# A change to a kernel

A Trainium2 kernel in raw Bass. Each change is traced through the code before it is run; then its result is given, and at the end why.

## The inputs

From the reference program:

~~~python
D_MODEL = 1024
BATCH = 1
SEQ = 256
DEPTH = 2
CHUNK = 64
RMS_EPS = 1e-6
DN_HEADS = 4
DN_DK = 128
DN_DV = 128
DN_CONV = 4
DN_QKV = 2 * DN_HEADS * DN_DK + DN_HEADS * DN_DV
DN_VAL = DN_HEADS * DN_DV
RET_HEADS = 4
RET_DK = 128
RET_DV = 128
RET_QK = RET_HEADS * RET_DK
RET_VAL = RET_HEADS * RET_DV
ROPE_BASE = 10000.0
GN_EPS = 1e-5
POOL_WINDOWS = (2, 4, 8, 16)
POOL_GROUPS = 4
POOL_GROUP = 128
POOL_WIDTH = POOL_GROUPS * POOL_GROUP
N_BRANCH = 3
D_FF = -(-8 * D_MODEL // (3 * 256)) * 256
IN_SIZES = (DN_QKV, DN_VAL, DN_HEADS, DN_HEADS, RET_QK, RET_QK, RET_VAL, RET_VAL, POOL_WIDTH, N_BRANCH * D_MODEL)
D_IN = sum(IN_SIZES)
HEAD_DIM = 64
ROPE_THETA = 10000.0
NORM_EPS = 1e-6
BLOCK = 128
A_HEADS = 6
IDX_HEADS = 8
IDX_DIM = 64
TOPK_MAX = 256
B_GROUPS = ((128, 1), (512, 4), (2048, 16))
B_HEADS_PER_GROUP = 4
B_HEADS = B_HEADS_PER_GROUP * len(B_GROUPS)
C_HEADS = 8
C_KV_HEADS = 2
C_WINDOW = 128
N_BRANCHES = 3
D_FF_2 = 4 * D_MODEL
def setup_inputs(seed=0):
    out = dict(first_inputs(seed))
    for name, value in second_inputs(seed + 1).items():
        if name != "x":
            out[name + "_2"] = value
    return out
def setup_inputs(seed=0):
    import zlib
    import numpy as np
    out = dict(_drawn_inputs(seed))
    spreads = {}
    factors = {'attn_norm_2': 3.274, 'idx_k_norm_2': 5.746, 'sinks_2': 8.0}
    for name, (base, spread) in spreads.items():
        noise = np.random.default_rng([zlib.crc32(name.encode()), seed]).standard_normal(out[name].shape)
        drawn = base * np.exp(spread * noise) if base else spread * noise
        out[name] = __import__('jax').numpy.asarray(drawn.astype(out[name].dtype))
    for name, factor in factors.items():
        out[name] = (out[name] * factor).astype(out[name].dtype)
    return out
~~~

## The kernel

This version passes the check below. Parts that the changes do not touch are left out, as marked.

~~~python
from contextlib import ExitStack
from itertools import chain
import numpy as np
import concourse.bass as bass
from concourse import mybir
F32 = mybir.dt.float32
F32R = mybir.dt.float32r
I32 = mybir.dt.int32
OP = mybir.AluOpType
AF = mybir.ActivationFunctionType
AX = mybir.AxisListType.X
P = 128
T = 256
D = 1024
DEPTH = 2
# ... lines 16 to 26 left out
    at = 0
# ... lines 28 to 49 left out
    def __init__(self, name, layer, ntile, nk, first, lead=False, tokens=False):
        self.name, self.layer, self.ntile, self.nk = name, layer, ntile, nk
        self.first, self.lead, self.tokens = first, lead, tokens
# ... lines 53 to 67 left out
    jobs, at = {}, [0]
    def add(name, layer, ntile, nk, ring=None, lead=False, tokens=False, chunks=None):
# ... lines 70 to 72 left out
        for m0 in range(0, ntile, 1 if tokens else 2):
# ... lines 74 to 78 left out
    for L in (0, 1):
# ... lines 80 to 95 left out
    for L in (2, 3):
# ... lines 97 to 113 left out
JOBS, NCHUNK = plan()
# ... lines 115 to 118 left out
        self.sem, self.value, self.n, self.counted = sem, {}, 0, False
    def up(self, *name, also=None):
        self.n += 1
        for key in (name, also):
            if key:
                assert self.value.setdefault(key, self.n) == self.n, key
        return self.sem, 1
    def now(self):
        assert self.n > 0
        return self.sem, self.n
    def at(self, *name):
        return self.sem, self.value[name] if self.counted else 1
# ... lines 131 to 138 left out
def wide(ap, axis, n):
    shape = list(ap.shape)
    shape.insert(axis, n)
    return ap.unsqueeze(axis).broadcast_to(shape)
def v3(t, n=T):
    return t[:, :].rearrange("p (m t) -> p m t", t=n)
def pair(t, j):
    return t[:, 512 * j:512 * j + 512]
def block(t, b):
    return t[:, 128 * b:128 * b + 128]
def rest(steps):
    for _ in steps:
        pass
# ... lines 152 to 161 left out
def after_step(steps, n, prepare):
    for i, s in enumerate(steps):
        yield s
        if i == n:
            prepare()
# ... lines 167 to 180 left out
STAGED = staged()
# ... lines 182 to 188 stand in the diff
ROPES += [(m, 2, "q2b") for m in range(11, 27, 2)]
def program(nc, ins, out):
    with ExitStack() as ctx:
        def sem(name):
            return ctx.enter_context(nc.semaphore(name))
        signals = []
        def signal(name):
            signals.append(Signal(sem(name)))
            return signals[-1]
        s_raw = [sem(f"raw{i}") for i in range(RAW)]
# ... lines 199 to 206 stand in the diff
        a_norm, v_norm, g_norm, e_norm = (signal(n) for n in ("norm_act", "norm_dve", "norm_pool", "norm_pe"))
        a_dn, v_dn, g_dn, e_dn = (signal(n) for n in ("delta_act", "delta_dve", "delta_pool", "delta_pe"))
        a_ret, v_ret, g_ret, e_ret = (signal(n) for n in ("ret_act", "ret_dve", "ret_pool", "ret_pe"))
        a_pool, g_pool, e_pool = (signal(n) for n in ("mean_act", "mean_pool", "mean_pe"))
        a_att, v_att, e_att = (signal(n) for n in ("att_act", "att_dve", "att_pe"))
        a_rope, v_rope, g_rope, e_rope = (signal(n) for n in ("rope_act", "rope_dve", "rope_pool", "rope_pe"))
        a_br, v_br, g_br = (signal(n) for n in ("branch_act", "branch_dve", "branch_pool"))
        a_ffn, v_ffn = signal("ffn_act"), signal("ffn_dve")
        at = [16640]
# ... lines 216 to 233 left out
        RSB = sb("RSB", [P, T])
# ... lines 235 to 239 left out
        def slot(i, n=1):
            return area[:, 1024 * i:1024 * (i + n)]
# ... lines 242 to 244 left out
        def C(name, table=CONST1):
            o, w = table[name]
            return cst[:, o:o + w]
        def C2(name):
            return C(name, CONST2)
        def Q(name, layer):
            first = layer < DEPTH
            o, w = (PAR1 if first else PAR2)[name]
            o += layer * N_PAR1 if first else DEPTH * N_PAR1 + (layer - DEPTH) * N_PAR2
            return par[:, o:o + w]
# ... lines 255 to 270 left out
        Z = slot(17)
        RQ, RK, RV, RG, PU = (slot(18 + i) for i in range(5))
        RQK = slot(18, 2)
        GT = slot(23, 2)
        XY = slot(12, 2)
        RF = slot(15)[:, 0:512]
        YY = slot(25, 2)
        OD = slot(27)
# ... lines 279 to 290 stand in the diff
        G_, GL = SM[:, 48:56], SM[:, 56:64]
# ... lines 292 to 295 left out
        QF = slot(0, 7)
        VT = slot(7, 2)
        LG = [slot(9, 3)[:, 1536 * i:1536 * i + 1536] for i in range(2)]
        PT = slot(12, 2)
        OO = slot(14, 3)
        REL = slot(17, 2)
# ... lines 302 to 308 stand in the diff
        IW = SS[:, 0:16]
        m8 = SS[:, 16:24]
        BRANCH = {"wdn": (BR0, OD, "gate0", GT), "wpool": (BR1, PC, "gate1", XY), "wret": (BR0, OR, "gate2", GT),
# ... lines 312 to 327 left out
        def gated(branch, L, m0):
            if branch in FIRST_BRANCH:
# ... lines 330 to 339 stand in the diff
            return VT[:, 960 * half + 768 + 64 * kv:960 * half + 832 + 64 * kv]
        def av(half):
            return VT[:, 960 * half + 896:960 * half + 960]
        class Round:
# ... lines 344 to 366 left out
            def key(self, i):
                return {"a": 3, "b": 17 + 2 * i + self.j, "c": 9 + self.j}[self.kind]
# ... lines 369 to 403 left out
        def sync(s):
# ... lines 405 to 420 left out
            fetch(3)
# ... lines 422 to 444 stand in the diff
                    i = a0 + 2 * r + 9 if r < 4 else a0 + 20 if r < 7 else b0 + 2 * (r - 7) + 9
                    exchanges.setdefault(i, []).append((exchange, L, r))
# ... lines 447 to 461 left out
        def scalar(a):
# ... lines 463 to 467 left out
            def act(dst, src, fn, scale=1.0, **more):
                if fn in (AF.Exp, AF.Ln):
                    ln_exp()
                elif fn in (AF.Silu, AF.Sigmoid, AF.Sin):
                    table[0] = str(fn)
                return a.activation(dst, src, fn, scale=scale, **more)
# ... lines 474 to 478 left out
            def project(name, L, evac=None, hook=None):
                for chunks, done in JOBS[name, L].steps():
                    for i in chunks:
                        for s in STAGED[i]:
                            split(s)
                    if hook and len(chunks) == 2:
                        hook()
                    for m0 in done:
                        if evac:
                            a.wait_ge(*proj.at(name, L, m0))
                            evac(m0)
                    yield
            def copy_of(name, L, m0):
                return bank[JOBS[name, L].banks[m0]]
# ... lines 493 to 499 left out
            def factor(norm, dst=RSB[:, :]):
                b = bank[NORM_BANK[norm]]
                a.wait_ge(*e_norm.at("sum", norm))
                act(dst, b[:, 0:T], AF.Ln, scale=1.0 / D, bias=C("eps6")).then_inc(*a_norm.up("log", norm))
                a.wait_ge(*a_norm.now())
                act(dst, dst, AF.Exp, scale=-0.5).then_inc(*a_norm.up("factor", norm))
# ... lines 506 to 522 left out
            def delta(L):
# ... lines 524 to 582 left out
                for j in range(2):
                    a.copy(pair(OD, j), bank[2 + j][:, :]).then_inc(*a_dn.up("OD", L, j))
                a.wait_ge(*a_dn.now())
                act(T0[:, :], OD[:, :], AF.Square).then_inc(*a_dn.up("square", L))
                yield 1
                for j in range(2):
                    a.wait_ge(*e_dn.at("osum", L, j))
                    act(pair(EG, j), bank[j][:, :], AF.Ln, scale=1.0 / 128, bias=C("eps6")).then_inc(*a_dn.up("olog", L, j))
# ... lines 591 to 593 left out
            def pooling(L):
                for _ in range(10):
                    yield
                for j in range(2):
                    b = bank[JOBS["mix", L][j]]
                    a.wait_ge(*e_pool.at("map", L, j))
                    for g in (2 * j, 2 * j + 1):
                        o = act(PC[:, T * g:T * g + T], b[:, T * (g % 2):T * (g % 2) + T], AF.Copy, scale=Q("pscale", L)[:, g:g + 1])
# ... lines 602 to 609 stand in the diff
                        z = act(KZ[:, 256 * h:256 * h + 256], bank[j][:, 256 * (h % 2):256 * (h % 2) + 256], AF.Copy, scale=C("zeta")[:, h:h + 1])
                    z.then_inc(*a_ret.up("KZ", L, j))
# ... lines 612 to 615 left out
                for j in range(2):
                    a.copy(pair(OR, j), bank[2 + j][:, :]).then_inc(*a_ret.up("OR", L, j))
                yield 2
                a.wait_ge(*v_ret.at("centred", L, 1))
                act(O2[:, :], OR[:, :], AF.Square).then_inc(*a_ret.up("square", L))
                yield 2
                for j in range(2):
                    a.wait_ge(*e_ret.at("var", L, j))
                    act(pair(SR, j), bank[j][:, :], AF.Ln, scale=1.0 / 128, bias=C("eps5")).then_inc(*a_ret.up("log", L, j))
                a.wait_ge(*a_ret.now())
                act(SR[:, :], SR[:, :], AF.Exp, scale=-0.5).then_inc(*a_ret.up("unit", L))
                yield 1
            def branch_high(name, L, *ready):
# ... lines 629 to 635 stand in the diff
                def begin():
                    for j in (0, 2):
                        a.wait_ge(*v_evac.at(gate, L, 2 * j + 2))
                        d = dst[:, 512 * j:512 * j + 1024]
                        act(d, d, AF.Sigmoid).then_inc(*a_br.up("gate", name, L, j))
                begin()
                if not merged:
                    yield from project(name, L)
                    return
                for chunks, done in JOBS[name, L].steps():
                    for i in chunks:
                        for s in STAGED[i]:
                            split(s)
                    for m0 in done:
                        if m0:
                            merge(name, L, m0 // 2 - 1)
                    yield
                merge(name, L, 3)
# ... lines 654 to 663 left out
            def first(L):
# ... lines 665 to 667 left out
                def silu(m0):
# ... lines 669 to 671 left out
                    if m0 < 8:
                        a.wait_ge(*a_dn.now())
                        act(SQ[:, c], QKV[:, c], AF.Square).then_inc(*a_dn.up("sq", L, m0))
                def conv(m0):
                    a.wait_ge(*v_evac.at("qkv", L, m0))
# ... lines 677 to 680 left out
                def hook():
# ... lines 682 to 689 stand in the diff
                qkv = project("qkv", L, conv, hook)
# ... lines 691 to 695 left out
                rest(qkv)
# ... lines 697 to 703 stand in the diff
                             branch("wpool", L))
                run(mixers(dn, pooling(L)), fill)
                run(retention(L), fill)
                a.wait_ge(*proj.at("wdn", L, 6))
# ... lines 708 to 713 left out
                def product(i):
                    a.wait_ge(*v_ffn.at("product", L, i))
                    a.copy(FH[:, i, :], FT[:, 512 * (i % 4):512 * (i % 4) + T]).then_inc(*a_ffn.up("high", L, i))
                def ffn(m0):
# ... lines 718 to 721 left out
                    a.wait_ge(*v_evac.at("gu", L, m0))
# ... lines 723 to 733 left out
            def positions():
                yield 4
                for name in ("sin", "cos"):
                    yield 1
                    yield 1
                    a.wait_ge(*v_rope.at("angle", name))
                    dst = SIN if name == "sin" else COS
                    act(dst, dst, AF.Sin).then_inc(*a_rope.up(name))
            def second(L):
                norm = f"attn{L}"
                def keys():
                    a.wait_ge(*e_rope.at("half", L))
                    dst = REL[:, 256:512]
# ... lines 747 to 763 stand in the diff
                def v_second(m0):
# ... lines 765 to 771 stand in the diff
                    nk = 128 * (half + 1)
                    per = 512 // nk
                    rel = REL[:, 0:8 * nk].rearrange("p (c n t) -> p c n t", c=2, t=nk)
# ... lines 775 to 783 left out
                def attend(x):
# ... lines 785 to 804 left out
                    yield
# ... lines 806 to 812 stand in the diff
                             branch("wb", L))
                def wb_high():
                    a.wait_ge(*proj.at("wa", L, 6))
# ... lines 816 to 820 left out
                def stream(then):
                    def evac(m0):
                        j = m0 // 2
                        high(then, j, *v_norm.at("added", then, j))
                        square(then, j)
# ... lines 826 to 862 left out
        def vector(v):
            def tt(dst, x, y, op):
                return v.tensor_tensor(dst, x, y, op)
            def ts(dst, x, s1, s2, op0, op1=None):
                return v.tensor_scalar(dst, x, s1, s2, op0, op1) if op1 else v.tensor_scalar(dst, x, s1, None, op0)
            def stt(dst, x, s, y, op0, op1):
                return v.scalar_tensor_tensor(out=dst, in0=x, scalar=s, in1=y, op0=op0, op1=op1)
# ... lines 870 to 873 left out
            def project(name, L, evac=None, hook=None):
                for chunks, done in JOBS[name, L].steps():
                    for i in chunks:
                        for s in STAGED[i]:
                            split(s)
                    if hook and len(chunks) == 2:
                        hook()
                    for m0 in done:
                        if evac:
                            evac(m0)
                    yield
            def bank_of(name, L, m0):
                return bank[JOBS[name, L].banks[m0]]
            def scaled(name, L, dst):
                def evac(m0):
                    v.wait_ge(*proj.at(name, L, m0))
                    tt(v3(dst[:, m0 * T:(m0 + 2) * T]), v3(bank_of(name, L, m0)), wide(RSB[:, :], 1, 2), OP.mult).then_inc(*v_evac.up(name, L, m0))
                return evac
# ... lines 892 to 896 left out
            def factor(norm):
                v.wait_ge(*a_norm.at("factor", norm))
                if norm in BY_TOKEN:
                    w = v3(SQ2[:, 0:T], 128)
                    tt(w, v3(RSB, 128), wide(C("eye"), 1, 2), OP.mult).then_inc(*v_norm.up())
                    v.wait_ge(*v_norm.now())
                    v.tensor_reduce(RST[:, :], w, AX, OP.add).then_inc(*v_norm.up("turned", norm))
# ... lines 904 to 922 left out
            def delta(L):
# ... lines 924 to 1000 left out
                for n in range(4):
# ... lines 1002 to 1006 left out
                    else:
                        v.wait_ge(*e_dn.at("WS", L, n))
                        stt(hv(VN)[r], hv(bank[0][r, :]), -1.0, u_c, OP.mult, OP.add).then_inc(*v_dn.up("vn", L, n))
                    yield 1
                    if n < 3:
# ... lines 1012 to 1014 left out
                        else:
                            v.wait_ge(*e_dn.at("o", L, n))
                            tt(hv(St), hv(St), wide(v3(EG)[:, :, 64 * n + 63], 2, 128), OP.mult).then_inc(*v_dn.up())
# ... lines 1018 to 1023 left out
                stt(OD[:, :], OD[:, :], Q("dnout", L), EG[:, :], OP.mult, OP.mult).then_inc(*v_dn.up())
                v.wait_ge(*v_dn.now())
                tt(OD[:, :], OD[:, :], Z[:, :], OP.mult).then_inc(*v_dn.up("out", L))
            def pooling(L):
# ... lines 1028 to 1044 stand in the diff
                        x = tt(ST[:, 256 * h:256 * h + 256].rearrange("p (s t) -> p s t", s=2),
                               bank[2 + j][:, 256 * (h % 2):256 * (h % 2) + 256].rearrange("p (s t) -> p s t", s=2),
                               wide(C("rmask")[:, 128 * h:128 * h + 128], 1, 2), OP.mult)
                    x.then_inc(*v_ret.up("ST", L, j))
                yield 2
                for n in range(3):
                    v.wait_ge(*e_ret.at("kv", L, n))
                    v.wait_ge(*v_ret.now())
                    for h in range(4):
                        src = bank[n % 2][:, 128 * h:128 * h + 128]
                        x = v.tensor_copy(rr(1, h), src) if n == 0 else stt(rr(n + 1, h), rr(n, h), CHUNK_DECAY[h], src, OP.mult, OP.add)
                    x.then_inc(*v_ret.up("R", L, n))
                    yield 1
                yield 2
                for j in range(2):
                    v.wait_ge(*e_ret.at("mean", L, j))
                    stt(pair(OR, j), bank[j][:, :], -1.0 / 128, pair(OR, j), OP.mult, OP.add).then_inc(*v_ret.up("centred", L, j))
# ... lines 1062 to 1076 left out
            def branch(name, L, merged=False):
                gate = BRANCH[name][3]
                def evac(m0):
                    c, b = slice(m0 * T, (m0 + 2) * T), bank_of(name, L, m0)
                    if m0 % 4 == 0:
                        v.wait_ge(*a_br.at("gate", name, L, m0 // 2))
                    v.wait_ge(*proj.at(name, L, m0))
                    if name in FIRST_BRANCH:
                        tt(YY[:, c], b[:, :], gate[:, c], OP.mult).then_inc(*v_evac.up(name, L, m0))
                        return
                    tt(gate[:, c], b[:, :], gate[:, c], OP.mult).then_inc(*v_evac.up(name, L, m0))
                    if m0 == 6:
                        v.wait_ge(*v_evac.now())
                        v.wait_ge(*gated(BRANCH_BEFORE[name], L, m0))
                        tt(YY[:, c], YY[:, c], gate[:, c], OP.add).then_inc(*v_br.up("sum", name, L, m0))
                    if merged and m0:
                        merge(L, m0 // 2 - 1)
# ... lines 1094 to 1106 left out
            def first(L):
# ... lines 1108 to 1134 left out
                tt(AB2, AB2, wide(RST[:, :], 2, 8), OP.mult).then_inc(*v_dn.up("ab", L))
# ... lines 1136 to 1141 left out
                v.wait_ge(s_lev[L], 16)
                def gate2(m0):
# ... lines 1144 to 1154 stand in the diff
                             branch("wpool", L))
                run(mixers(dn, pooling(L)), fill)
                run(retention(L), fill)
# ... lines 1158 to 1170 left out
                def ffn(m0):
                    i = m0 // 2
                    v.wait_ge(*proj.at("gu", L, m0))
# ... lines 1174 to 1186 left out
            def positions():
                ang, n = ROPE[:, 0:256], ROPE[:, 256:512]
# ... lines 1189 to 1197 left out
                for name, dst, turn in (("sin", SIN, 0.0), ("cos", COS, 0.25)):
# ... lines 1199 to 1202 left out
                    ts(n, n, big, None, OP.subtract).then_inc(*v_rope.up())
                    v.wait_ge(*v_rope.now())
                    yield 1
                    stt(dst, n, -6.28125, ang, OP.mult, OP.add).then_inc(*v_rope.up())
                    v.wait_ge(*v_rope.now())
                    stt(dst, n, -c2, dst, OP.mult, OP.add).then_inc(*v_rope.up())
                    v.wait_ge(*v_rope.now())
                    stt(dst, n, -c3, dst, OP.mult, OP.add).then_inc(*v_rope.up())
                    v.wait_ge(*v_rope.now())
                    yield 1
                    if turn:
                        ts(dst, dst, float(np.float32(np.pi / 2)), None, OP.add).then_inc(*v_rope.up())
                        v.wait_ge(*v_rope.now())
                    ts(dst, dst, 3.1415925, -3.1415925, OP.min, OP.max).then_inc(*v_rope.up("angle", name))
            def second(L):
                norm = f"attn{L}"
                def tables():
                    factor(norm)
                    v.wait_ge(*a_rope.at("cos"))
# ... lines 1222 to 1252 stand in the diff
                    here, there = SC[:, 0:nk], SC[:, 256:256 + nk]
                    causal = C2(f"mA{half}")
                    v.wait_ge(*a_evac.at("v2b", L, 1))
# ... lines 1256 to 1279 left out
                def attend(x):
# ... lines 1281 to 1313 left out
                    src, dst = bank[5][:, 0:64 * x.nh], OTK[:, 0:64 * x.nh]
# ... lines 1315 to 1317 left out
                    else:
                        tt(dst.rearrange("p (n c d) -> p n c d", c=2, d=64), src.rearrange("p (n c d) -> p n c d", c=2, d=64),
                           wide(x.den.rearrange("p (c n) -> p n c", c=2), 3, 64), OP.mult).then_inc(*v_att.up("out", L, t))
                    yield
                def gate2(m0):
                    if m0 == 0:
# ... lines 1324 to 1330 stand in the diff
                             branch("wb", L))
                run(attention(index, attend), fill)
# ... lines 1333 to 1335 left out
                def stream(name, then):
                    def evac(m0):
                        j = m0 // 2
                        v.wait_ge(*proj.at(name, L, m0))
                        tt(xp(j), xp(j), bank[j][:, :], OP.add).then_inc(*v_norm.up("added", then, j))
                        if then == "last":
                            return
                        if j:
                            low(then, j - 1)
                        if j == 3:
                            low(then, 3)
# ... lines 1347 to 1380 left out
        def gpsimd(g):
            def tt(dst, x, y, op):
                return g.tensor_tensor(dst, x, y, op)
# ... lines 1384 to 1387 left out
            def project(name, L, evac=None):
                for chunks, done in JOBS[name, L].steps():
                    for i in chunks:
                        for s in STAGED[i]:
                            split(s)
                    for m0 in done:
                        if evac:
                            evac(m0)
                    yield
# ... lines 1397 to 1431 left out
            def pooling(L):
                PU3, A3, B3 = v3(PU), v3(PA), v3(PB)
                def copy(dst, src):
                    g.tensor_copy(dst, src).then_inc(*g_pool.up())
                    g.wait_ge(*g_pool.now())
# ... lines 1437 to 1439 left out
                g.wait_ge(*v_evac.at("pu", L, 2))
# ... lines 1441 to 1454 left out
                op(B3[:, :, 16:T], B3[:, :, 16:T], wide(C("cntw"), 2, T - 16), OP.mult)
                yield
                tt(PB[:, :], PB[:, :], PU[:, :], OP.subtract).then_inc(*g_pool.up("means", L))
# ... lines 1458 to 1468 stand in the diff
                    x = tt(q, q, wide(C("xi")[:, 64 * h:64 * h + 64], 1, 4), OP.mult)
                x.then_inc(*g_ret.up("q", L))
# ... lines 1471 to 1476 left out
            def branch(name, L):
                gate = BRANCH[name][3]
                def evac(m0):
                    if name not in FIRST_BRANCH and m0 < 6:
                        c = slice(m0 * T, (m0 + 2) * T)
                        g.wait_ge(*v_evac.at(name, L, m0))
                        g.wait_ge(*gated(BRANCH_BEFORE[name], L, m0))
                        tt(YY[:, c], YY[:, c], gate[:, c], OP.add).then_inc(*g_br.up("sum", name, L, m0))
                yield from project(name, L, evac)
# ... lines 1486 to 1490 left out
            def first(L):
# ... lines 1492 to 1495 left out
                next(dn)
# ... lines 1497 to 1503 stand in the diff
                rest(fill)
                rest(branch("wret", L))
# ... lines 1506 to 1510 left out
            def second(L):
# ... lines 1512 to 1521 stand in the diff
                def q2b(m0):
                    if m0 > 2:
                        rope(5 + m0 // 2)
# ... lines 1525 to 1533 left out
                fill = chain(project("q2b", L, q2b),
# ... lines 1535 to 1554 left out
        def tensor(e):
# ... lines 1556 to 1729 left out
            def delta(L):
# ... lines 1731 to 1823 left out
                for j in range(2):
                    fresh(j, a_dn.at("olog", L, j))
                    mm(bank[j][:, :], C("ones"), pair(T0, j), True, True).then_inc(*e_dn.up("osum", L, j))
                yield 2
            def pooling(L):
# ... lines 1829 to 1831 left out
                for j in range(2):
# ... lines 1833 to 1835 left out
                        c = 64 + 128 * g
                        x = mm(bank[b][:, T * (g % 2):T * (g % 2) + T], small[:, c:c + 128], PB[:, T * g:T * g + T], True, True)
# ... lines 1838 to 1846 stand in the diff
                for j in range(2):
# ... lines 1848 to 1852 left out
                e.wait_ge(*a_evac.at("rv", L, 1))
# ... lines 1854 to 1861 left out
                e.wait_ge(*v_ret.at("R", L, 2))
                e.wait_ge(*g_ret.at("q", L))
# ... lines 1864 to 1884 left out
            def branch(name, L):
                h, lo = BRANCH[name][0]
                yield from project(name, L, h, lo, lambda j: v_br.at("low", name, L))
            def first(L):
# ... lines 1889 to 1908 left out
                fill = chain(project("pu", L, *h), project("z", L, *h), project("rqk", L, *h), by_token("rv", L), project("rg", L, *h),
# ... lines 1910 to 1918 left out
            def second(L):
                norm = f"attn{L}"
                h = hh, hl, stream_ready(norm)
                def key(m0):
                    if m0 == 10:
                        e.wait_ge(*a_rope.at("keysquare", L))
                        fresh(3, a_rope.at("keylog", L))
                        mm(bank[3][:, 0:T], C2("half"), REL[:, 0:T], True, True).then_inc(*e_rope.up("half", L))
                rest(project("q2a", L, *h, lambda: norm_sum(norm), key))
                rest(by_token("v2a", L))
                rest(by_token("v2b", L))
                def index(half):
# ... lines 1931 to 1937 stand in the diff
                            fresh(2 * c + k, a_att.at("rel", L, half, c, k))
# ... lines 1939 to 1943 left out
                def attend(x):
# ... lines 1945 to 1953 stand in the diff
                        else:
# ... lines 1955 to 1968 left out
                    if t == 0:
                        e.wait_ge(*a_evac.at("v2b", L, 1))
# ... lines 1971 to 1985 left out
                fill = chain(project("q2b", L, *h), project("gate0", L, *h), project("gate1", L, *h), branch("wa", L),
# ... lines 1987 to 2019 left out
def constants1():
    c = np.zeros((P, N_CONST1), np.float32)
    def put(name, a):
        o, w = CONST1[name]
        c[:, o:o + w] = a
# ... lines 2025 to 2035 left out
    put("levT", np.concatenate([a.T for a in lev], 1))
# ... lines 2037 to 2043 stand in the diff
    put("xi", np.concatenate([np.exp((t[:, 0:64] + 1) * g) for g in lg], 1))
    put("zeta", np.concatenate([np.exp((63 - p % 64) * g) * 128 ** -0.5 for g in lg], 1))
    put("cnt", np.concatenate([1.0 / np.minimum(t[:, 0:16] + 1, w) for w in (2, 4, 8, 16)], 1))
# ... lines 2047 to 2049 left out
    rest = 2.0 * np.pi - 6.28125
# ... lines 2051 to 2053 left out
def constants2():
    c = np.zeros((P, N_CONST2), np.float32)
    def put(name, a):
        o, w = CONST2[name]
        c[:, o:o + w] = a
# ... lines 2059 to 2062 left out
    put("eps6", 1e-6)
    put("eps5", 1e-5)
# ... lines 2065 to 2071 stand in the diff
        neg = lambda ok: np.where(ok, 0.0, NEG)
        put(f"mA{half}", neg(s <= t))
# ... lines 2074 to 2142 left out
        def put(table, dst, name, a):
            o, n = table[name]
            dst[l][:, o:o + n] = a
# ... lines 2146 to 2190 left out
~~~

## The check

Each version is built for the chip and then run in the instruction-level simulator with its race detector on. The run must end, and the outputs must be finite and agree with the reference within bounds. A version can fail by a data race, a semaphore race, a deadlock, NaN or inf, wrong values, a read of memory that it has not written, or a refusal by the build. The simulator fills memory that was never written with NaN and refuses most reads of bytes that still belong to an earlier tile. The race detector takes semaphore waits and drains, with what follows from them, as order. Queue order serves between TensorE's matmuls and transposes, except in the row-tile case below; on another engine it does not order a compute instruction's write after an earlier compute instruction's read, whatever the distance. It also counts as data races, when nothing orders them, two engines on one PSUM bank and 32-partition quadrant, reads included; two matmuls from different row tiles of one tiling mode into one bank and quadrant; and two Pool instructions in which different Q7 cores both read or both write the same 16 partitions, the cores being counted from each operand's start partition. A wait on an engine's compute instruction covers its earlier compute instructions. Most reads of SBUF or PSUM bytes last written under another tensor's name are refused, padding included.

## Change 1, to the kernel above

~~~diff
--- before.py
+++ after.py
@@ -182,7 +182,7 @@
 NORM_BANK = {"mixpre0": 0, "ffnpre0": 0, "mixpre1": 4, "ffnpre1": 0, "attn2": 4, "mlp2": 0, "attn3": 4, "mlp3": 0,
              "last": 7}
 BY_TOKEN = ("mixpre0", "mixpre1", "attn2", "attn3")
-ON_ACT = ("rqk", "rv", "q2a", "q2b", "v2a", "v2b")
+ON_ACT = ("rv", "v2a", "v2b")
 FIRST_BRANCH = ("wdn", "wa")
 BRANCH_BEFORE = {"wpool": "wdn", "wret": "wpool", "wb": "wa", "wc": "wb"}
 ROPES = [(0, 2, "q2a"), (2, 2, "q2a"), (4, 2, "q2a"), (6, 2, "q2a"), (8, 1, "key"), (9, 1, "q2a"), (10, 1, "q2a")]
@@ -199,8 +199,8 @@
         s_x = [sem(f"ldx{i}") for i in range(4)]
         s_lev = [sem(f"ldlev{i}") for i in range(DEPTH)]
         s_small = [sem(f"ldsmall{i}") for i in range(DEPTH)]
-        s_half = [sem(f"half{i}") for i in range(2)]
-        s_swap = [sem(f"swap{i}") for i in range(DEPTH)]
+        s_half = [sem(f"half{i}") for i in range(4)]
+        s_swap = [sem(f"swap{i}") for i in range(4)]
         s_par, s_head, s_c1, s_c2, s_pos, s_out = (sem(n) for n in ("ldpar", "ldhead", "ldc1", "ldc2", "ldpos", "out"))
         hi, lo_v, lo_g, proj = signal("whi"), signal("wlo_dve"), signal("wlo_pool"), signal("proj")
         a_evac, v_evac = signal("evac_act"), signal("evac_dve")
@@ -279,12 +279,12 @@
         BR0 = slot_r("B0H", 28, 4), slot_r("B0L", 29, 4)
         BR1 = slot_r("B1H", 11, 4), slot_r("B1L", 14, 4)
         BR2 = slot_r("B2H", 11, 4), slot_r("B2L", 13, 4)
-        R0, R1, TW = slot(0, 2), slot(2, 2), slot(28, 2)
+        TW, TS = slot(28, 2), slot(24)
         KZ, ST, RR, OR, SR, O2 = slot(4), slot(5), slot(6, 2), slot(8), slot(9), slot(10)
         PA, PB, PC = slot(25), slot(26), slot(22)
         FH, FL = slot_r("FH", 0, 32), slot_r("FL", 8, 32)
         FT = slot(25, 2)
-        COSR, SINR = RF[:, 0:T], RF[:, T:2 * T]
+        COSR, SINR = slot(23)[:, 0:T], slot(23)[:, T:2 * T]
         SQ2, MT2, RS = slot(18, 2), slot(20, 2), slot(22)
         DIAG, ACC, ACE, RSC = (RS[:, c:c + w] for c, w in ((0, 256), (256, 4), (264, 2), (272, 2)))
         a_, be, g_, eg, kx = (SM[:, 16 * i:16 * i + 8] for i in (0, 1, 2, 4, 5))
@@ -302,7 +302,7 @@
         SC, SS, RT = slot(19), slot(20), slot(21)
         OTK, AM = slot(22)[:, 0:384], slot(22)[:, 512:896]
         CS = slot(27)
-        SWAP = slot(25)
+        SWAP, SWAP2 = slot(24), slot(25)
         ROPE, POS = slot(23), slot(24).bitcast(I32)
         QF3, OO3 = v3(QF), v3(OO)
         COS, SIN, COSN, SINN = (CS[:, 256 * i:256 * i + 256] for i in range(4))
@@ -330,10 +330,11 @@
                 return v_evac.at(branch, L, m0)
             return (g_br if m0 < 6 else v_br).at("sum", branch, L, m0)
         def swapped(L, r):
-            return s_half[r % 2], 64 * ((L - DEPTH) * ((len(ROPES) + 1 - r % 2) // 2) + r // 2 + 1)
-        def halves(r):
-            n = ROPES[r][1]
-            return SWAP[:, 512 * (r % 2):512 * (r % 2) + n * T]
+            return s_half[r % 4], 64 * ((L - DEPTH) * ((len(ROPES) + 3 - r % 4) // 4) + r // 4 + 1)
+        def products(r):
+            n = ROPES[r][1] * T
+            c = 512 * (r % 2)
+            return (RT, FT[:, 1024:2048])[r // 2 % 2][:, c:c + n], (SWAP, SWAP2)[r // 2 % 2][:, c:c + n]
         def bv(half, head):
             return VT[:, 960 * half + 64 * head:960 * half + 64 * head + 64]
         def cv(half, kv):
@@ -422,23 +423,21 @@
             s.dma_start(cst[:, HEAD:N_CONST1], ins["const1"][:, HEAD:N_CONST1]).then_inc(s_c1, 16)
             s.dma_start(LEV, ins["lev"]).then_inc(s_lev[0], 16)
             def exchange(L, r):
-                m, n, kind = ROPES[r]
-                if kind == "key":
-                    s.wait_ge(*v_rope.at("keyed", L))
-                else:
-                    s.wait_ge(*a_evac.at(kind, L, (m - (11 if kind == "q2b" else 0)) // 2 * 2))
-                if r > 1:
-                    s.wait_ge(*v_rope.at("sin", L, r - 2))
+                src, dst = products(r)
+                s.wait_ge(*v_rope.at("sin", L, r))
+                if r > 3:
+                    s.wait_ge(*g_rope.at("add", L, r - 4))
                 for p in range(0, P, 32):
                     q = p ^ 32
-                    s.dma_start(halves(r)[p:p + 32, :], QF[q:q + 32, m * T:(m + n) * T]).then_inc(s_half[r % 2], 16)
-            def exchange_all(L):
-                s.wait_ge(*a_evac.at("rqk", L, 6))
+                    s.dma_start(dst[p:p + 32, :], src[q:q + 32, :]).then_inc(s_half[r % 4], 16)
+            def exchange_rqk(L, j):
+                s.wait_ge(*v_ret.at("sin", L, j))
                 for p in (0, 64):
-                    s.dma_start(TW[p:p + 64, :], RQK[64 - p:128 - p, :]).then_inc(s_swap[L], 16)
+                    s.dma_start(pair(TW, j)[p:p + 64, :], pair(TS, j % 2)[64 - p:128 - p, :]).then_inc(s_swap[j], 16)
             exchanges = {}
             for L in (0, 1):
-                exchanges[JOBS["rqk", L].first + 15] = [(exchange_all, L)]
+                for j in range(4):
+                    exchanges[JOBS["rqk", L].first + 2 * j + 9] = [(exchange_rqk, L, j)]
             for L in (2, 3):
                 a0, b0 = JOBS["q2a", L].first, JOBS["q2b", L].first
                 for r in range(len(ROPES)):
@@ -602,8 +601,6 @@
                     o.then_inc(*a_pool.up("out", L, j))
                 yield
             def retention(L):
-                yield 2
-                yield 2
                 for j in range(2):
                     a.wait_ge(*e_ret.at("KT", L, j))
                     for h in (2 * j, 2 * j + 1):
@@ -629,7 +626,7 @@
                 nk = JOBS[name, L].nk
                 a.wait_ge(*ready)
                 if name == "wdn":
-                    a.wait_ge(*v_ret.at("rs", L))
+                    a.wait_ge(*g_ret.at("rot", L, 3))
                 a.copy(BRANCH[name][0][0][:, 0:nk, :].rearrange("p k t -> p (k t)"), BRANCH[name][1]).then_inc(*a_br.up("high", name, L))
             def branch(name, L, merged=False):
                 gate, dst = BRANCH[name][2:]
@@ -682,8 +679,6 @@
                     factor(norm)
                     a.wait_ge(s_small[L], 16)
                     a.copy(SW[:, :, 0:8], sm3).then_inc(*a_dn.up("SW", L))
-                def rqk(m0):
-                    a.copy(RQK[:, m0 * T:(m0 + 2) * T], copy_of("rqk", L, m0)[:, :]).then_inc(*a_evac.up("rqk", L, m0))
                 def rv(m0):
                     a.wait_ge(*v_norm.at("turned", norm))
                     act(RV[:, 512 * m0:512 * m0 + 512], copy_of("rv", L, m0)[:, :], AF.Copy, scale=RST[:, m0:m0 + 1]).then_inc(*a_evac.up("rv", L, m0))
@@ -697,7 +692,7 @@
                 silu(10)
                 if L == 0:
                     a.wait_ge(s_c1, 16)
-                fill = chain(project("pu", L), project("z", L), project("rqk", L, rqk), project("rv", L, rv), project("rg", L), project("gate0", L),
+                fill = chain(project("pu", L), project("z", L), project("rqk", L), project("rv", L, rv), project("rg", L), project("gate0", L),
                              after_step(project("gate1", L), 3, lambda: branch_high("wdn", L, *v_dn.at("out", L))),
                              branch("wdn", L),
                              late(lambda: branch_high("wpool", L, *a_pool.at("out", L, 1)), project("gate2", L)),
@@ -747,17 +742,12 @@
                     act(dst, bank[3][:, 0:T], AF.Ln, scale=1.0 / 64, bias=C("eps6")).then_inc(*a_rope.up("keylog", L))
                     a.wait_ge(*a_rope.now())
                     act(dst, dst, AF.Exp, scale=-0.5).then_inc(*a_rope.up("keyunit", L))
-                def q_evac(name, base):
-                    def evac(m0):
-                        n = min(2, JOBS[name, L].ntile - m0)
-                        m = m0 + base
-                        if m == 10:
-                            keys()
-                        a.copy(QF[:, m * T:(m + n) * T], copy_of(name, L, m0)[:, 0:n * T]).then_inc(*a_evac.up(name, L, m0))
-                        if m == 8:
-                            a.wait_ge(*v_rope.at("key", L))
-                            act(REL[:, 0:T], QF[:, 8 * T:9 * T], AF.Square).then_inc(*a_rope.up("keysquare", L))
-                    return evac
+                def key(m0):
+                    if m0 == 8:
+                        a.wait_ge(*v_rope.at("key", L))
+                        act(REL[:, 0:T], QF[:, 8 * T:9 * T], AF.Square).then_inc(*a_rope.up("keysquare", L))
+                    if m0 == 10:
+                        keys()
                 def v_first(m0):
                     a.wait_ge(*v_norm.at("turned", norm))
                     act(VT[:, 960 * m0:960 * m0 + 512], copy_of("v2a", L, m0)[:, :], AF.Copy, scale=RST[:, m0:m0 + 1]).then_inc(*a_evac.up("v2a", L, m0))
@@ -765,7 +755,7 @@
                     b, r = copy_of("v2b", L, m0), RST[:, m0:m0 + 1]
                     act(VT[:, 960 * m0 + 512:960 * m0 + 960], b[:, 0:448], AF.Copy, scale=r)
                     act(IW[:, 8 * m0:8 * m0 + 8], b[:, 448:456], AF.Copy, scale=r).then_inc(*a_evac.up("v2b", L, m0))
-                rest(project("q2a", L, q_evac("q2a", 0), lambda: factor(norm)))
+                rest(project("q2a", L, key, lambda: factor(norm)))
                 rest(project("v2a", L, v_first))
                 rest(project("v2b", L, v_second))
                 def index(half):
@@ -806,7 +796,7 @@
                     a.wait_ge(*e_att.at("out", L, t))
                     a.copy(OO3[:, x.dst:x.dst + x.nh // 2, 128 * x.half:128 * x.half + 128],
                            bank[3][:, 0:64 * x.nh].rearrange("p (n t) -> p n t", t=128)).then_inc(*a_att.up("OO", L, t))
-                fill = chain(project("q2b", L, q_evac("q2b", 11)), project("gate0", L),
+                fill = chain(project("q2b", L), project("gate0", L),
                              after_step(project("gate1", L), 5, lambda: branch_high("wa", L, *a_att.at("OO", L, 1))),
                              branch("wa", L),
                              after_step(project("gate2", L), 5, lambda: wb_high()),
@@ -1028,17 +1018,6 @@
                 for _ in range(11):
                     yield
             def retention(L):
-                v.wait_ge(*v_dn.now())
-                tt(COSR, C("cos"), RSB[:, :], OP.mult).then_inc(*v_ret.up("cos", L))
-                tt(SINR, C("sin"), RSB[:, :], OP.mult).then_inc(*v_ret.up("sin", L))
-                v.wait_ge(*v_ret.now())
-                v.wait_ge(s_swap[L], 32)
-                tt(v3(R1), v3(TW), wide(SINR, 1, 8), OP.mult).then_inc(*v_ret.up("rs", L))
-                yield 2
-                v.wait_ge(*v_ret.now())
-                v.wait_ge(*g_ret.at("rc", L))
-                tt(RQK[:, :], R0[:, :], R1[:, :], OP.add).then_inc(*v_ret.up("rot", L))
-                yield 2
                 for j in range(2):
                     v.wait_ge(*e_ret.at("S", L, j))
                     for h in (2 * j, 2 * j + 1):
@@ -1144,11 +1123,28 @@
                     if m0 == 0:
                         v.wait_ge(*v_evac.at("wdn", L, 6))
                     scaled("gate2", L, GT)(m0)
+                def gate0(m0):
+                    if m0 == 0:
+                        v.wait_ge(s_swap[2], 32 * (L + 1))
+                        v.wait_ge(s_swap[3], 32 * (L + 1))
+                    scaled("gate0", L, GT)(m0)
+                def rqk(m0):
+                    j = m0 // 2
+                    if j == 0:
+                        tt(COSR, C("cos"), RSB[:, :], OP.mult).then_inc(*v_ret.up())
+                        tt(SINR, C("sin"), RSB[:, :], OP.mult).then_inc(*v_ret.up())
+                        v.wait_ge(*v_ret.now())
+                    if j > 1:
+                        v.wait_ge(s_swap[j - 2], 32 * (L + 1))
+                    v.wait_ge(*proj.at("rqk", L, m0))
+                    b = v3(bank_of("rqk", L, m0))
+                    tt(v3(pair(TS, j % 2)), b, wide(SINR, 1, 2), OP.mult).then_inc(*v_ret.up("sin", L, j))
+                    tt(v3(pair(RQK, j)), b, wide(COSR, 1, 2), OP.mult).then_inc(*v_evac.up("rqk", L, m0))
                 def wdn():
                     v.wait_ge(*a_pool.at("out", L, 1))
                     yield from branch("wdn", L)
-                fill = chain(project("pu", L, scaled("pu", L, PU)), project("z", L, scaled("z", L, Z)), project("rqk", L), project("rv", L),
-                             project("rg", L, scaled("rg", L, RG)), project("gate0", L, scaled("gate0", L, GT)),
+                fill = chain(project("pu", L, scaled("pu", L, PU)), project("z", L, scaled("z", L, Z)), project("rqk", L, rqk), project("rv", L),
+                             project("rg", L, scaled("rg", L, RG)), project("gate0", L, gate0),
                              after_step(project("gate1", L, scaled("gate1", L, XY)), 3, lambda: branch_low("wdn", L)),
                              wdn(),
                              late(lambda: branch_low("wpool", L), project("gate2", L, gate2)),
@@ -1222,31 +1218,34 @@
                     tt(COSN, COS, RSB[:, :], OP.mult).then_inc(*v_rope.up())
                     tt(SINN, SIN, RSB[:, :], OP.mult).then_inc(*v_rope.up("tables", L))
                     v.wait_ge(*v_rope.now())
-                def rope(r):
+                def rope(r, src, cos=COSN, sin=SINN):
                     m, n, kind = ROPES[r]
-                    f, t = QF[:, m * T:(m + n) * T], RT[:, 512 * (r % 2):512 * (r % 2) + n * T]
-                    v.wait_ge(*swapped(L, r))
-                    tt(v3(t), v3(halves(r)), wide(SIN if kind == "key" else SINN, 1, n), OP.mult).then_inc(*v_rope.up("sin", L, r))
-                    v.wait_ge(*v_rope.now())
-                    v.wait_ge(*g_rope.at("cos", L, r))
-                    tt(f, f, t, OP.add).then_inc(*v_rope.up("add", L, r))
+                    t = products(r)[0]
+                    if r > 3:
+                        v.wait_ge(*swapped(L, r - 4))
+                    tt(v3(t), v3(src), wide(sin, 1, n), OP.mult).then_inc(*v_rope.up("sin", L, r))
+                    return tt(v3(QF[:, m * T:(m + n) * T]), v3(src), wide(cos, 1, n), OP.mult)
                 def q2a(m0):
-                    f = QF[:, 8 * T:9 * T]
-                    if m0 > 2:
-                        rope(m0 // 2 - 2)
+                    b = bank_of("q2a", L, m0)
+                    v.wait_ge(*proj.at("q2a", L, m0))
                     if m0 == 8:
-                        v.wait_ge(*a_evac.at("q2a", L, 8))
-                        tt(f, f, RSB[:, :], OP.mult).then_inc(*v_rope.up("key", L))
+                        tt(QF[:, 8 * T:9 * T], b[:, 0:T], RSB[:, :], OP.mult).then_inc(*v_rope.up("key", L))
+                        x = rope(5, b[:, T:2 * T])
+                    else:
+                        x = rope(m0 // 2, b[:, :]) if m0 < 8 else rope(6, b[:, 0:T])
+                    x.then_inc(*v_evac.up("q2a", L, m0))
                 def key():
                     f = QF[:, 8 * T:9 * T]
                     v.wait_ge(*a_rope.at("keyunit", L))
-                    stt(f, f, Q("idxk", L), REL[:, 256:512], OP.mult, OP.mult).then_inc(*v_rope.up("keyed", L))
+                    stt(f, f, Q("idxk", L), REL[:, 256:512], OP.mult, OP.mult).then_inc(*v_rope.up())
+                    v.wait_ge(*v_rope.now())
+                    rope(4, f, COS, SIN).then_inc(*v_rope.up("keyed", L))
                 def q2b(m0):
-                    if m0 > 2:
-                        rope(5 + m0 // 2)
+                    v.wait_ge(*proj.at("q2b", L, m0))
+                    rope(7 + m0 // 2, bank_of("q2b", L, m0)[:, :]).then_inc(*v_evac.up("q2b", L, m0))
                 rest(project("q2a", L, q2a, tables))
                 rest(after_step(project("v2a", L), 0, key))
-                rest(after_step(after_step(after_step(project("v2b", L), 0, lambda: rope(4)), 1, lambda: rope(5)), 2, lambda: rope(6)))
+                rest(project("v2b", L))
                 def index(half):
                     nk = 128 * (half + 1)
                     rel = REL[:, 0:8 * nk].rearrange("p (c n t) -> p c n t", c=2, t=nk)
@@ -1324,7 +1323,7 @@
                         v.wait_ge(*v_evac.at("wa", L, 6))
                     scaled("gate2", L, GT)(m0)
                 fill = chain(project("q2b", L, q2b),
-                             after_step(after_step(project("gate0", L, scaled("gate0", L, GT)), 0, lambda: rope(13)), 2, lambda: rope(14)),
+                             project("gate0", L, scaled("gate0", L, GT)),
                              after_step(project("gate1", L, scaled("gate1", L, REL)), 5, lambda: branch_low("wa", L)),
                              branch("wa", L),
                              after_step(project("gate2", L, gate2), 5, lambda: branch_low("wb", L)),
@@ -1458,11 +1457,6 @@
                 for _ in range(5):
                     yield
             def retention(L):
-                g.wait_ge(*a_evac.at("rqk", L, 6))
-                g.wait_ge(*v_ret.at("cos", L))
-                tt(v3(R0), v3(RQK), wide(COSR, 1, 8), OP.mult).then_inc(*g_ret.up("rc", L))
-                yield 2
-                yield 2
                 g.wait_ge(*e_ret.at("S", L, 1))
                 for h in range(4):
                     q = v3(RQ, 64)[:, 4 * h:4 * h + 4, :]
@@ -1497,7 +1491,12 @@
                 rest(qkv)
                 if L == 0:
                     g.wait_ge(s_c1, 16)
-                fill = chain(*(project(n, L) for n in ("pu", "z", "rqk", "rv", "rg", "gate0", "gate1")), branch("wdn", L),
+                def rotated(m0):
+                    for j in (m0, m0 + 1):
+                        g.wait_ge(s_swap[j], 32 * (L + 1))
+                        g.wait_ge(*v_evac.at("rqk", L, 2 * j))
+                        tt(pair(RQK, j), pair(RQK, j), pair(TW, j), OP.add).then_inc(*g_ret.up("rot", L, j))
+                fill = chain(*(project(n, L) for n in ("pu", "z", "rqk", "rv")), project("rg", L, rotated), project("gate0", L), project("gate1", L), branch("wdn", L),
                              project("gate2", L), branch("wpool", L))
                 run(mixers(dn, pooling(L)), fill)
                 run(retention(L), fill)
@@ -1512,10 +1511,9 @@
                 def rope(r):
                     m, n, kind = ROPES[r]
                     f = QF[:, m * T:(m + n) * T]
-                    if r == 0:
-                        g.wait_ge(*v_rope.at("tables", L))
                     g.wait_ge(*swapped(L, r))
-                    tt(v3(f), v3(f), wide(COS if kind == "key" else COSN, 1, n), OP.mult).then_inc(*g_rope.up("cos", L, r))
+                    g.wait_ge(*(v_rope.at("keyed", L) if kind == "key" else v_evac.at(kind, L, (m - (11 if kind == "q2b" else 0)) // 2 * 2)))
+                    tt(f, f, products(r)[1], OP.add).then_inc(*g_rope.up("add", L, r))
                 def q2a(m0):
                     if m0 > 2:
                         rope(m0 // 2 - 2)
@@ -1838,9 +1836,7 @@
                     x.then_inc(*e_pool.up("map", L, j))
                 yield
             def retention(L):
-                yield 2
-                yield 2
-                e.wait_ge(*v_ret.at("rot", L))
+                e.wait_ge(*g_ret.at("rot", L, 3))
                 fresh2(0, lambda j: a_ret.at("KZ", L, j))
                 turned(e_ret, ("KT", L), RK, 0)
                 fresh2(2, lambda j: v_ret.at("ST", L, j))
@@ -1931,7 +1927,7 @@
                     nk = 128 * (half + 1)
                     per = 512 // nk
                     qs = slice(128 * half, 128 * half + 128)
-                    e.wait_ge(*v_rope.at("add", L, 4))
+                    e.wait_ge(*g_rope.at("add", L, 6))
                     for c in range(2):
                         r = slice(64 * c, 64 * c + 64)
                         for k in range(4 // per):
@@ -1945,9 +1941,9 @@
                     t, nk = x.turn, x.nk
                     qs = slice(128 * x.half, 128 * x.half + 128)
                     if t == 2:
-                        e.wait_ge(*v_rope.at("add", L, 12))
+                        e.wait_ge(*g_rope.at("add", L, 12))
                     if t == 6:
-                        e.wait_ge(*v_rope.at("add", L, 14))
+                        e.wait_ge(*g_rope.at("add", L, 14))
                     for q, (b, c0, heads) in enumerate(x.plan):
                         if c0:
                             e.wait_ge(*e_att.at("scores", L, t, 0))
@@ -2037,7 +2033,7 @@
     inv = np.float32(10000.0) ** (-np.arange(64, dtype=np.float32) / 64)
     ang = inv.astype(np.float32)[:, None] * np.arange(T, dtype=np.float32)[None, :]
     put("cos", np.tile(np.cos(ang.astype(np.float64)), (2, 1)))
-    put("sin", np.concatenate([-np.sin(ang.astype(np.float64)), np.sin(ang.astype(np.float64))], 0))
+    put("sin", np.concatenate([np.sin(ang.astype(np.float64)), -np.sin(ang.astype(np.float64))], 0))
     lg = [float(g) for g in LOG_GAMMA]
     put("rmask", np.concatenate([np.where(same, np.exp(np.abs(p - f) * g), 0) * 128 ** -0.5 for g in lg], 1))
     t = np.arange(T)[None, :]
@@ -2065,7 +2061,7 @@
     put("one", 1.0)
     put("half", p // 64 == f // 64)
     inv = np.float32(10000.0) ** (-np.arange(32, dtype=np.float32) / 32)
-    put("inv", np.concatenate([-inv, inv, -inv, inv])[:, None])
+    put("inv", np.concatenate([inv, -inv, inv, -inv])[:, None])
     for half in range(2):
         t = p + 128 * half
         s = np.arange(128 * (half + 1))[None, :]
~~~

### Trace

1. The diff, hunk by hunk.
- `ON_ACT` drops rqk, q2a and q2b, so their PSUM banks are freed by VectorE.
- `s_half` and `s_swap` become four semaphores each.
- `TS = slot(24)` appears, `COSR`/`SINR` move from slot 15 to slot 23, and R0/R1 go.
- `SWAP` moves to slot 24 and `SWAP2` is slot 25.
- `swapped` counts modulo 4, and `products(r)` gives source (slot 21 or 26) and swap buffer (24 or 25).
- `exchange` and `exchange_rqk` move sine products instead of raw values.
- ScalarE loses the copies and keeps `key`. `branch_high` for wdn waits on `g_ret.at("rot", L, 3)`.
- VectorE gets `gate0`, `rqk`, and a rope that reads PSUM. `key` now calls `rope(4, f, COS, SIN)`.
- GpSimd does the final adds (`rotated`, `rope`). TensorE waits on those adds.
- The signs of "sin" and "inv" flip.

2. Do the signs still give a rotation? First half: `TS` holds x·sin on rows 0-63 and -x·sin on rows 64-127. The DMA with `RQK`-like halves writes rows 0-63 of TW from rows 64-127, so the top gets -x_bottom·sin and the bottom +x_top·sin. That equals the old sum. Second half: "inv" is +,-,+,- per 32 rows and the exchange uses `q = p ^ 32`, so block 0 gets -x1·sin. Cosine is even. The signs agree.

3. Are the semaphore counts right? `s_swap[j]` gets two DMAs of 16 per layer, which matches `32 * (L + 1)`: 32, then 64. `ROPES` has 7 + 8 = 15 entries. Residue 0 has r = 0, 4, 8, 12 and (15+3-0)//4 = 4; residue 3 has 3, 7, 11 and (15+0)//4 = 3. Each exchange adds 64. For r = 4 at L = 2, `swapped` is 64·2 = 128. The next increment on a semaphore waits on `g_rope.at("add", L, r - 4)`, which GpSimd reaches only after its own wait on `swapped`. So different increments cannot meet one wait.

4. First-half `rqk`, by hand. j = 0 writes COSR and SINR, then waits `v_ret.now()`, then writes TS[0:512] and RQK[0:512]. j = 1 writes TS[512:1024]. j = 2 overwrites TS[0:512] after `v.wait_ge(s_swap[j - 2], 32 * (L + 1))`, which covers the DMA's read. j = 3 is alike. `rotated` at m0 = 0 takes j = 0, 1, and at m0 = 2 takes j = 2, 3, each after the swap and `v_evac.at("rqk", L, 2 * j)`. TensorE reads RQK after rot 3. Those paths are ordered.

5. GT covers slots 23-24, so does `gate0` overwrite COSR while it can still be read? The swap-3 wait follows "sin" 3, but the last COSR read comes one instruction after that signal. Another path is needed. GpSimd waits `v_evac.at("rqk", L, 6)` in rg, and TensorE must also have rqk's evacuation before its bank is reused. How either reaches gate0's projection lies in omitted lines (JOBS, STAGED), so this stays undecided and is not counted.

6. Does the wdn high copy land on TW while it is read? B0H is slot 28. ScalarE now waits `g_ret.at("rot", L, 3)`, which covers GpSimd's four reads of TW. This closes.

7. q2a on VectorE. m0 = 0, 2, 4, 6 run r = 0 to 3: the sine product goes from PSUM to slot 21 or 26, the cosine product from PSUM to QF. Each instruction has one PSUM input and one SBUF input, which is within the one-PSUM-input limit in the Trainium skill's PSUM page. m0 = 8 writes the key into QF[8T:9T] and runs r = 5, which waits on swap 1; m0 = 10 runs r = 6 and waits on swap 2. Source and destination differ in all of these.

8. Is there a cycle around r = 4? VectorE's `key` waits on keyunit, which follows TensorE's "half" at m0 = 10. SP's exchange 4 waits on "sin" 4 and on GpSimd's add 0. Exchanges 5 and 6 are queued behind it, but VectorE's r = 5 and r = 6 need only swaps 1 and 2, issued at a0+11 and a0+13. r = 8 in q2b needs swap 4, which by then has its sources. No cycle is seen in the printed lines.

9. Now `key` at r = 4. The lines are `f = QF[:, 8 * T:9 * T]`, then the `stt(f, f, ...)` with `v.wait_ge(*v_rope.now())`, then `rope(4, f, COS, SIN).then_inc(*v_rope.up("keyed", L))`. `ROPES[4]` is (8, 1, "key"), so m = 8, n = 1. r > 3, so `v.wait_ge(*swapped(L, r - 4))` waits on swap 0. Next, `tt(v3(t), v3(src), wide(sin, 1, n), OP.mult).then_inc(*v_rope.up("sin", L, r))` reads src = QF[:, 2048:2304] and writes t in RT[0:256].
The next VectorE instruction is `return tt(v3(QF[:, m * T:(m + n) * T]), v3(src), wide(cos, 1, n), OP.mult)`. Its destination is QF[:, 2048:2304], the very bytes the sine product reads.

10. Does anything order that write after that read? Between the two lines there is no `v.wait_ge`. The swap-0 wait stands before the sine product, and the `v_rope.now()` wait in `key` comes before the call. The "sin" increment is awaited by SP only, and SP's result returns to VectorE much later. Both instructions are on VectorE, where the check states that queue order does not order a write after an earlier read at any distance. The Trainium skill's VectorE page also says the per-instruction DRAIN is a start-to-start gap and not a visibility fence. The cosine product reading and writing f within one instruction is harmless; the pair across two instructions is not.

11. Is r = 4 the only such call? All other calls take src from a PSUM bank, so only the key's rope rewrites its source. It is reached on every schedule, at L = 2 and again at L = 3.

12. Second-half gate0 writes GT slot 24 (m0 = 4, 6), which now overlaps SWAP used by r = 12 (columns 0-511) and r = 13 (512-1023). `scaled` waits only on proj; whether that covers GpSimd's adds depends on unprinted lines. Likewise wa's YY writes over slots 25-26 after r = 14. These are possible races, not decided here.

13. Weighing: signs, counts, slot reuse of TS and the issue order hold. The certain fault is the key's in-place cosine write after an unawaited sine read of QF[2048:2304] on VectorE. It needs no special timing for the detector, and nothing certain precedes it. The places in steps 5 and 12 would be the same class. The forecast is a data race reported at the key's rope in layer 2.

Verdict before the run: it fails with a data race (chance of passing: 5 in 100).

### Result

The version passed the check. It also gave the right result on a Trainium2 chip.

## Why change 1 passed

A near version failed with a semaphore race:

~~~text
SemaphoreRace: SP (I-146) increments semaphore 116:swap0 from 32 to 48 and is not ordered after DVE (I-4793)'s wait for it >= 32, which can be met by SP (I-139) (incremented it to 16), SP (I-140) (incremented it to 32) and also by SP (I-140) (incremented it to 32) and this update: on hardware the wait may pass after either.
~~~

From that version to this one:

~~~diff
--- before.py
+++ after.py
@@ -201,5 +201,5 @@
         s_small = [sem(f"ldsmall{i}") for i in range(DEPTH)]
         s_half = [sem(f"half{i}") for i in range(4)]
-        s_swap = [sem(f"swap{i}") for i in range(DEPTH)]
+        s_swap = [sem(f"swap{i}") for i in range(4)]
         s_par, s_head, s_c1, s_c2, s_pos, s_out = (sem(n) for n in ("ldpar", "ldhead", "ldc1", "ldc2", "ldpos", "out"))
         hi, lo_v, lo_g, proj = signal("whi"), signal("wlo_dve"), signal("wlo_pool"), signal("proj")
@@ -434,5 +434,5 @@
                 s.wait_ge(*v_ret.at("sin", L, j))
                 for p in (0, 64):
-                    s.dma_start(pair(TW, j)[p:p + 64, :], pair(TS, j % 2)[64 - p:128 - p, :]).then_inc(s_swap[L], 16)
+                    s.dma_start(pair(TW, j)[p:p + 64, :], pair(TS, j % 2)[64 - p:128 - p, :]).then_inc(s_swap[j], 16)
             exchanges = {}
             for L in (0, 1):
@@ -602,5 +602,4 @@
                 yield
             def retention(L):
-                yield 2
                 for j in range(2):
                     a.wait_ge(*e_ret.at("KT", L, j))
@@ -1020,5 +1019,4 @@
                     yield
             def retention(L):
-                yield 2
                 for j in range(2):
                     v.wait_ge(*e_ret.at("S", L, j))
@@ -1128,5 +1126,6 @@
                 def gate0(m0):
                     if m0 == 0:
-                        v.wait_ge(s_swap[L], 128)
+                        v.wait_ge(s_swap[2], 32 * (L + 1))
+                        v.wait_ge(s_swap[3], 32 * (L + 1))
                     scaled("gate0", L, GT)(m0)
                 def rqk(m0):
@@ -1137,5 +1136,5 @@
                         v.wait_ge(*v_ret.now())
                     if j > 1:
-                        v.wait_ge(s_swap[L], 32 * (j - 1))
+                        v.wait_ge(s_swap[j - 2], 32 * (L + 1))
                     v.wait_ge(*proj.at("rqk", L, m0))
                     b = v3(bank_of("rqk", L, m0))
@@ -1459,5 +1458,4 @@
                     yield
             def retention(L):
-                yield 2
                 g.wait_ge(*e_ret.at("S", L, 1))
                 for h in range(4):
@@ -1496,5 +1494,5 @@
                 def rotated(m0):
                     for j in (m0, m0 + 1):
-                        g.wait_ge(s_swap[L], 32 * (j + 1))
+                        g.wait_ge(s_swap[j], 32 * (L + 1))
                         g.wait_ge(*v_evac.at("rqk", L, 2 * j))
                         tt(pair(RQK, j), pair(RQK, j), pair(TW, j), OP.add).then_inc(*g_ret.up("rot", L, j))
~~~

The place most exposed is the reuse of `TS`. The sine product for j = 2 overwrites the half that exchange 0 is sending, and two DMAs of 16 each report that exchange. `v.wait_ge(s_swap[j - 2], 32 * (L + 1))` keeps it right, because `s_swap[j]` receives only exchange j. Layer 1 increments it again only after `v_ret.at("sin", L, j)` of that layer, which VectorE issues after its layer 0 waits. GpSimd's wait reaches VectorE through `rot`, TensorE and the retention waits.

The near version put all four exchanges on `s_swap[L]` and waited for `32 * (j - 1)`, which is 32 at j = 2. The message names swap0 and a DVE wait for at least 32: I-139 and I-140 bring it to 16 and 32, and I-146 takes it to 48, ordered neither after that wait nor after both of those increments. These are likely exchange 0's two DMAs and the first of exchange 1. The rule comes from the message and from the Trainium skill's DMA page, which asks for one semaphore per in-flight slot.

`key`'s two products were not reported. The cosine product itself reads each element of f before writing it. Why the detector accepts the pair is not shown; the chip's result was right.

The trace in hindsight. Steps 10 and 13 went wrong, and the verdict with them; steps 9 and 11 describe the code correctly. They call `return tt(v3(QF[:, m * T:(m + n) * T]), v3(src), wide(cos, 1, n), OP.mult)` a certain race with the sine product's read. The missing wait was read correctly, but step 10 dismissed the in-place form in half a sentence. For r = 4 the writer takes the same f as its input, element for element, so on one in-order VectorE stream its write of an element follows its own read, which likely follows the sine product's. That was visible in the call `rope(4, f, COS, SIN)`. The printed check rule, taken literally, would still flag the pair, so the run contradicts that reading, and "certain" was too strong.

Step 10 also cited the DRAIN warning, which the VectorE page gives for a read after a write.

Step 3 checked only the totals of `s_swap` and tested which increments could meet a wait only for `s_half`. Its reason there was too wide: the wait on `g_rope.at("add", L, r - 4)` stands under `if r > 3`, so the first four exchanges of layer 3, which raise the same semaphores again, do not have it and wait only on that layer's "sin". The faults suspected in steps 5 and 12 were not reported in the passing version; their ordering lines are left out.

To carry over. When several DMA exchanges in flight are counted, check that each increment a wait does not count is ordered after that wait or after the increments it counts. Before calling a same-engine in-place overwrite certain, check whether the overwriting instruction itself reads the same elements.
